# A change to a kernel

A Trainium2 kernel in Tile. Each change is traced through the code before it is run; then its result is given, and at the end why.

## The inputs

From the reference program:

~~~python
D_MODEL = 2048
BATCH = 1
SEQ = 512
DEPTH = 1
N_META = 16
EXPAND = 2
D_MIX = EXPAND * D_MODEL
D_CONV_BR = D_MIX // 2
D_SSD = D_MIX - D_CONV_BR
SSD_HEAD_DIM = 64
SSD_HEADS = D_SSD // SSD_HEAD_DIM
SSD_GROUPS = 8
SSD_HEADS_PER_GROUP = SSD_HEADS // SSD_GROUPS
SSD_STATE = 128
SSD_CONV_WIDTH = 4
SSD_CHUNK = 128
D_XBC = D_SSD + 2 * SSD_GROUPS * SSD_STATE
CONF_WIDTH = 31
D_IN_PROJ = 3 * D_CONV_BR + D_SSD + D_XBC + SSD_HEADS
EPS = 1e-5
kernel_name = "hymba_conformer_ssd_hybrid"
_first_inputs = setup_inputs
_narrow_inputs = setup_inputs
~~~

The reference program's inputs, by name, type and shape:

~~~text
x: float32 [1, 512, 2048]
meta_tokens: float32 [16, 2048]
norm_w: float32 [1, 2048]
w_in: float32 [1, 2048, 12320]
conf_dw_w: float32 [1, 31, 2048]
conf_dw_b: float32 [1, 2048]
conf_ln_g: float32 [1, 2048]
conf_ln_b: float32 [1, 2048]
ssd_conv_w: float32 [1, 4, 4096]
ssd_conv_b: float32 [1, 4096]
dt_bias: float32 [1, 32]
A_log: float32 [1, 32]
D_skip: float32 [1, 32]
ssd_norm_w: float32 [1, 2048]
w_out: float32 [1, 4096, 2048]
final_norm_w: float32 [2048]
~~~

## The kernel

This version passes the check below. Parts that the changes do not touch are left out, as marked.

~~~python
from contextlib import ExitStack
import concourse.bass as bass
import concourse.tile as tile
from concourse import mybir
from concourse.masks import make_identity
from concourse._compat import with_exitstack
F32 = mybir.dt.float32
F32R = mybir.dt.float32r
I32 = mybir.dt.int32
BF16 = mybir.dt.bfloat16
AF = mybir.ActivationFunctionType
ALU = mybir.AluOpType
PSUM = bass.MemoryType.PSUM
DRAM = bass.MemoryType.DRAM
P = 128
D = 2048
KT = D // P
SEQ = 512
META = 16
L = SEQ + META
NA = META + 2 * P
NB = 2 * P
HALVES = ((0, NA), (NA, NB))
GROUPS = 8
HPG = 4
HEADS = GROUPS * HPG
PD = 64
CONVW = 31
EPS = 1e-5
C_VAL, C_GATE, C_SILU, C_Z, C_XS, C_B, C_C, C_DT = (
    0, 2048, 4096, 6144, 8192, 10240, 11264, 12288)
C_END = 12320
DT0 = C_END - P
DTP = C_DT - DT0
NCH = 5
EARLY = 100000
WARM = 84
LAG = 3
class Weights:
    def __init__(self, tc, pool, sources, ahead):
        self.tc, self.nc, self.pool = tc, tc.nc, pool
        self.sources, self.ahead = sources, ahead
        self.ready, self.emitted, self.taken = [], 0, 0
    def load(self, i):
        src = self.sources[i]
        n = src.shape[1]
        raw = self.pool.tile([P, 1024], F32, tag="wraw", bufs=3, name=f"wraw{i}")
        self.nc.sync.dma_start(raw.rearrange("p (k c) -> p k c", k=n), src)
        return raw, n
    def split(self, i, raw, n, engine, parts=1):
        nc = self.nc
        hi = self.pool.tile([P, 1024], F32R, tag="whi", bufs=3, name=f"whi{i}")
        lo = self.pool.tile([P, 1024], F32R, tag="wlo", bufs=3, name=f"wlo{i}")
        for q in range(parts):
            c = slice(q * 1024 // parts, (q + 1) * 1024 // parts)
            nc.scalar.copy(hi[:, c], raw[:, c])
            engine.tensor_sub(lo[:, c], raw[:, c], hi[:, c].bitcast(F32))
        self.ready.append((hi.rearrange("p (k c) -> p k c", k=n),
                           lo.rearrange("p (k c) -> p k c", k=n)))
        self.emitted = i + 1
    def prime(self, count):
        for i in range(self.emitted, min(count, len(self.sources))):
            with self.tc.high_priority(offset=EARLY):
                raw, n = self.load(i)
                self.split(i, raw, n, self.nc.vector)
    def next(self):
        self.prime(self.taken + 1 + self.ahead)
        self.taken += 1
        return self.ready.pop(0)
@with_exitstack
def kernel_body(
# ... lines 72 to 75 left out
    norm_w: bass.AP,
    w_in: bass.AP,
    conf_dw_w: bass.AP,
    conf_dw_b: bass.AP,
# ... lines 80 to 86 left out
    ssd_norm_w: bass.AP,
    w_out: bass.AP,
    final_norm_w: bass.AP,
    out: bass.AP,
):
    nc = tc.nc
    V, S, G, T = nc.vector, nc.scalar, nc.gpsimd, nc.tensor
    def early(offset=2000):
        return tc.high_priority(offset=offset)
    def chan_units(c0):
        return [w_in[0, h * 1024:(h + 1) * 1024, c0:c0 + P].rearrange("(k p) c -> p k c", p=P)
                for h in range(2)]
    def z_units(c0):
        return [w_in[0, q * 512:(q + 1) * 512, c0:c0 + 2 * P].rearrange("(k p) c -> p k c", p=P)
                for q in range(4)]
    KORDER = list(range(16, 32)) + list(range(16))
    def out_units(cb):
        return [w_out[0, KORDER[2 * i] * P:(KORDER[2 * i] + 2) * P,
                      cb * 512:(cb + 1) * 512].rearrange("(k p) c -> p k c", p=P)
                for i in range(16)]
    plan = [("dt", 0)]
    for g in range(GROUPS):
        plan += [("xs", 2 * g), ("xs", 2 * g + 1), ("B", g), ("C", g),
                 ("pair", 2 * g), ("z", g), ("pair", 2 * g + 1)]
    plan += [("cs", j) for j in range(KT)]
    sources = []
    for kind, j in plan:
        if kind == "dt":
            sources += chan_units(DT0)
        elif kind == "xs":
            sources += chan_units(C_XS + P * j)
        elif kind == "B":
            sources += chan_units(C_B + P * j)
        elif kind == "C":
            sources += chan_units(C_C + P * j)
        elif kind == "pair":
            sources += chan_units(C_GATE + P * j) + chan_units(C_VAL + P * j)
        elif kind == "z":
            sources += z_units(C_Z + 2 * P * j)
        else:
            sources += chan_units(C_SILU + P * j)
    for cb in range(4):
        sources += out_units(cb)
    ctx.enter_context(tc.manual_schedule(engines={mybir.EngineType.PE}))
    cp = ctx.enter_context(tc.tile_pool(name="cp", bufs=1, side="left"))
    hnp = ctx.enter_context(tc.tile_pool(name="hnp", bufs=1, side="left"))
    wp = ctx.enter_context(tc.tile_pool(name="wp", bufs=1, side="left"))
    cvp = ctx.enter_context(tc.tile_pool(name="cvp", bufs=1, side="left"))
    dr = ctx.enter_context(tc.tile_pool(name="dr", bufs=1, space=DRAM))
    mmp = ctx.enter_context(tc.tile_pool(name="mmp", bufs=4, space=PSUM))
    smp = ctx.enter_context(tc.tile_pool(name="smp", bufs=4, space=PSUM))
    def mm_bank(name):
        return mmp.tile([P, 512], F32, tag="mm", name=name)
    def sm_bank(name):
        return smp.tile([P, 512], F32, tag="sm", name=name)
    stream = Weights(tc, wp, sources, ahead=3)
    def rsqrt(dst, v, tmp_pool, n, tag):
        y = tmp_pool.tile([P, n], F32, tag=tag + "y", name=tag + "y")
        t = tmp_pool.tile([P, n], F32, tag=tag + "t", name=tag + "t")
        V.tensor_scalar(y.bitcast(I32), v.bitcast(I32), 1, None, op0=ALU.arith_shift_right)
        V.tensor_scalar(y.bitcast(I32), y.bitcast(I32), -1, 0x5F3759DF,
                        op0=ALU.mult, op1=ALU.add)
        for step in range(3):
            V.tensor_mul(t, y, y)
            V.scalar_tensor_tensor(t, t, -0.5, v, op0=ALU.mult, op1=ALU.mult)
            V.scalar_tensor_tensor(dst if step == 2 else y, t, 1.5, y,
                                   op0=ALU.add, op1=ALU.mult)
    ap_stack = ExitStack()
    ap = ap_stack.enter_context(tc.tile_pool(name="ap", bufs=1, side="right"))
    def sqrt_rsqrt(dst, v, root, tmp_pool, n, tag):
        y = tmp_pool.tile([P, n], F32, tag=tag + "y", name=tag + "y")
        t = tmp_pool.tile([P, n], F32, tag=tag + "t", name=tag + "t")
        V.reciprocal(y, root)
        V.tensor_mul(t, y, y)
        V.scalar_tensor_tensor(t, t, -0.5, v, op0=ALU.mult, op1=ALU.mult)
        V.scalar_tensor_tensor(dst, t, 1.5, y, op0=ALU.add, op1=ALU.mult)
    ident = cp.tile([P, P], F32, name="ident")
    make_identity(nc, ident)
    ones = cp.tile([P, P], F32, name="ones")
    G.memset(ones, 1.0)
    tri = ap.tile([P, P], F32, name="tri")
    G.affine_select(tri, ones, pattern=[[1, P]], compare_op=ALU.is_ge, fill=0.0,
                    base=0, channel_multiplier=-1)
    strict = ap.tile([P, P], F32, name="strict")
    G.affine_select(strict, ones, pattern=[[-1, P]], compare_op=ALU.is_ge, fill=0.0,
                    base=-1, channel_multiplier=1)
    m16 = ap.tile([P, 1], F32, name="m16")
    G.affine_select(m16, ones[:, 0:1], pattern=[[0, 1]], compare_op=ALU.is_ge, fill=0.0,
                    base=META - 1, channel_multiplier=-1)
    avg = cp.tile([P, P], F32, name="avg")
    G.memset(avg, 1.0 / D)
    eps = cp.tile([P, 1], F32, name="eps")
    G.memset(eps, EPS)
    cw = ap.tile([P, CONVW * KT], F32, name="cw")
    scw = ap.tile([P, P], F32, name="scw")
    prm = cp.tile([P, 96], F32, name="prm")
    DWB, LNG, LNB, SCB, SNW = 0, 16, 32, 48, 80
    hnh, hnl = [], []
    dtt = ap.tile([P, NCH, HEADS], F32, name="dtt")
    acum = ap.tile([P, NCH, HEADS], F32, name="acum")
    expa = ap.tile([P, NCH, HEADS], F32, name="expa")
    dts = ap.tile([P, NCH, HEADS], F32, name="dts")
    dec = ap.tile([P, NCH, HEADS], F32, name="dec")
    dskip = ap.tile([P, HEADS], F32, name="dskip")
    bias_b = ap.tile([P, HEADS], F32, name="bias_b")
    a_b = ap.tile([P, HEADS], F32, name="a_b")
    acum_d = dr.tile([P, P], F32, name="acum_d")
    yssd_d = dr.tile([KT, P, SEQ], F32, name="yssd_d")
    with tc.tile_pool(name="st", bufs=1, side="right") as st:
        xm = st.tile([META, D], F32, name="xm")
        xt = [st.tile([P, D], F32, name=f"xt{i}") for i in range(4)]
        nwr = st.tile([KT, P], F32, name="nwr")
        pr = st.tile([96, P], F32, name="pr")
        scwr = st.tile([P, P], F32, name="scwr")
        cwr = st.tile([124, 4, P], F32, name="cwr")
        nw = st.tile([P, KT], F32, name="nw")
        warm = st.tile([P, 1], F32, name="warm")
        junk = st.tile([P, D], BF16, name="junk")
        junk2 = st.tile([P, D], BF16, name="junk2")
        ss = st.tile([P, 8], F32, name="ss")
        var = st.tile([P, 5], F32, name="var")
        root = st.tile([P, 5], F32, name="root")
        rs = st.tile([P, 5], F32, name="rs")
        for k in range(KT):
            hnh.append(hnp.tile([P, L], F32R, tag="hn", bufs=2 * KT, name=f"hnh{k}"))
            hnl.append(hnp.tile([P, L], F32R, tag="hn", bufs=2 * KT, name=f"hnl{k}"))
        H, Q3 = D // 2, 3 * D // 4
        def square_act(i, t, rows):
            S.activation(junk[:rows, :t.shape[1]], t, AF.Square, accum_out=ss[:rows, i:i + 1])
        def square_dve(i, t, rows):
            V.tensor_tensor_reduce(out=junk2[:rows, :t.shape[1]], in0=t, in1=t, scale=1.0,
                                   scalar=0.0, op0=ALU.mult, op1=ALU.add,
                                   accum_out=ss[:rows, i:i + 1])
        def rstd_of(i, n):
            c = slice(i, i + n)
            S.activation(root[:, c], ss[:, c], AF.Sqrt, bias=eps, scale=1.0 / D)
            V.tensor_scalar(var[:, c], ss[:, c], 1.0 / D, EPS, op0=ALU.mult, op1=ALU.add)
            sqrt_rsqrt(rs[:, c], var[:, c], root[:, c], st, n, f"sr{i}")
        def scale(engine, t, c0, n, i, rows=P):
            engine.tensor_scalar(t[:, c0:c0 + n], t[:, c0:c0 + n], rs[:rows, i:i + 1], None,
                                 op0=ALU.mult)
        def fill(bank, k, c0, n):
            hi, lo = hnh[k], hnl[k]
            S.activation(hi[:, c0:c0 + n], bank[:, :n], AF.Copy, scale=nw[:, k:k + 1])
            V.scalar_tensor_tensor(lo[:, c0:c0 + n], bank[:, :n], nw[:, k:k + 1],
                                   hi[:, c0:c0 + n].bitcast(F32),
                                   op0=ALU.mult, op1=ALU.subtract)
        def tok_a(k):
            ks = slice(k * P, (k + 1) * P)
            b = sm_bank(f"hta{k}")
            T.transpose(b[:, META:META + P], xt[0][:, ks], ident)
            T.transpose(b[:, META + P:NA], xt[1][:, ks], ident)
            T.transpose(b[:, 0:META], xm[:, ks], ident[:META, :META])
            fill(b, k, 0, NA)
        def tok_b(k):
            ks = slice(k * P, (k + 1) * P)
            b = sm_bank(f"htb{k}")
            T.transpose(b[:, 0:P], xt[2][:, ks], ident)
            T.transpose(b[:, P:2 * P], xt[3][:, ks], ident)
            fill(b, k, NA, NB)
        def three(o, hi, lo, kk, c0, n, first, last):
            T.matmul(o, hi, hnh[kk][:, c0:c0 + n], start=first, stop=False)
            T.matmul(o, hi, hnl[kk][:, c0:c0 + n], start=False, stop=False)
            T.matmul(o, lo, hnh[kk][:, c0:c0 + n], start=False, stop=last)
        dt_banks = [mm_bank(f"dt_{h}") for h in range(2)]
        def dt_step(h, k):
            hi, lo = stream.ready[k // 8]
            c0, n = HALVES[h]
            three(dt_banks[h][:, :n], hi[:, k % 8], lo[:, k % 8], k, c0, n, k == 0, k == KT - 1)
        ENG = mybir.EngineType
        with tc.manual_schedule(engines={ENG.SP, ENG.Activation, ENG.DVE, ENG.Pool}):
            nc.sync.dma_start(xm, meta_tokens)
            nc.sync.dma_start(xt[0], x[0, 0:P])
            nc.sync.dma_start(xt[1][:, :H], x[0, P:2 * P, :H])
            nc.sync.dma_start(xt[1][:, H:], x[0, P:2 * P, H:])
            nc.sync.dma_start(nwr, norm_w[0].rearrange("(j p) -> j p", p=P))
            u0 = stream.load(0)
            u1 = stream.load(1)
            nc.sync.dma_start(xt[2], x[0, 2 * P:3 * P])
            nc.sync.dma_start(xt[3], x[0, 3 * P:4 * P])
            u2 = stream.load(2)
            for r0, src in ((0, conf_dw_b), (16, conf_ln_g), (32, conf_ln_b), (48, ssd_conv_b),
                            (80, ssd_norm_w)):
                n = src.shape[1] // P
                G.dma_start(pr[r0:r0 + n], src[0].rearrange("(j p) -> j p", p=P))
            G.dma_start(scwr, ssd_conv_w[0].rearrange("k (j p) -> (k j) p", p=P))
            V.memset(ss, 0.0)
            S.activation(warm, eps, AF.Sqrt)
            pw = mm_bank("pw")
            pn = sm_bank("pn")
            for i in range(WARM):
                T.transpose(pw[:, 0:P], ident, ident)
            T.transpose(pn[:, 0:KT], nwr, ident[:KT, :KT])
            square_dve(0, xm, META)
            square_act(1, xt[0], P)
            square_act(5, xt[1][:, :H], P)
            rstd_of(0, 2)
            square_act(6, xt[1][:, H:], P)
            scale(V, xm, 0, D, 0, META)
            scale(V, xt[0], 0, H, 1)
            V.tensor_add(ss[:, 2:3], ss[:, 5:6], ss[:, 6:7])
            rstd_of(2, 1)
            scale(V, xt[1], 0, 512, 2)
            S.copy(nw, pn[:, 0:KT])
            stream.split(0, *u0, G, parts=2)
            def late_params():
                G.dma_start(bias_b, dt_bias.to_broadcast([P, HEADS]))
                G.dma_start(a_b, A_log.to_broadcast([P, HEADS]))
                G.dma_start(dskip, D_skip.to_broadcast([P, HEADS]))
                G.dma_start(cwr, conf_dw_w[0].rearrange("k (j p) -> (k j) p", p=P)
                            .rearrange("(q r) p -> r q p", q=4))
            extra = {
                0: lambda: scale(V, xt[1], 512, 512, 2),
                1: lambda: scale(V, xt[0], H, 512, 1),
                2: lambda: stream.split(1, *u1, G),
                3: lambda: scale(V, xt[1], H, 512, 2),
                4: lambda: square_act(5, xt[2][:, :H], P),
                5: lambda: scale(V, xt[0], Q3, 512, 1),
                6: lambda: square_act(6, xt[2][:, H:], P),
                7: lambda: scale(V, xt[1], Q3, 512, 2),
                8: lambda: square_act(7, xt[3][:, :H], P),
                9: lambda: V.tensor_add(ss[:, 3:4], ss[:, 5:6], ss[:, 6:7]),
                10: lambda: (square_act(6, xt[3][:, H:], P), rstd_of(3, 1)),
                11: lambda: scale(V, xt[2], 0, H, 3),
                12: lambda: V.tensor_add(ss[:, 4:5], ss[:, 6:7], ss[:, 7:8]),
                13: lambda: rstd_of(4, 1),
                14: lambda: (scale(V, xt[3], 0, 512, 4), scale(G, xt[3], 512, 512, 4),
                             scale(G, xt[3], H, 512, 4), scale(G, xt[3], Q3, 512, 4)),
                15: lambda: scale(V, xt[2], H, 512, 3),
            }
            for k in range(KT):
                tok_a(k)
                extra[k]()
                if k == 2:
                    late_params()
                if k >= LAG:
                    dt_step(0, k - LAG)
            extra = {
                4: lambda: scale(V, xt[2], Q3, 512, 3),
                8: lambda: stream.split(2, *u2, G),
            }
            for k in range(KT):
                tok_b(k)
                extra.get(k, lambda: None)()
                if k < LAG:
                    dt_step(0, KT - LAG + k)
                else:
                    dt_step(1, k - LAG)
            for k in range(KT - LAG, KT):
                dt_step(1, k)
        stream.next()
        stream.next()
        pp = sm_bank("pp")
        T.transpose(pp[:, 0:96], pr, ident[:96, :96])
        V.tensor_copy(prm, pp[:, 0:96])
        pp2 = sm_bank("pp2")
        T.transpose(pp2[:, 0:P], scwr, ident)
        V.tensor_copy(scw, pp2[:, 0:P])
        pp3 = sm_bank("pp3")
        for q in range(4):
            T.transpose(pp3[:, q * 124:(q + 1) * 124], cwr[:, q], ident[:124, :124])
        V.tensor_scalar(cw, pp3[:, 0:496], 0.5, None, op0=ALU.mult)
        side_work = []
        def tick():
            if side_work:
                try:
                    next(side_work[0])
                except StopIteration:
                    side_work.pop(0)
        def drain():
            while side_work:
                tick()
        def chan_tile(name, halves):
            banks = [mm_bank(f"{name}_{h}") for h in range(len(halves))]
            for u in range(2):
                hi, lo = stream.next()
                for h, (c0, n) in enumerate(halves):
                    for k in range(8):
                        three(banks[h][:, :n], hi[:, k], lo[:, k], 8 * u + k, c0, n,
                              u == 0 and k == 0, u == 1 and k == 7)
                    tick()
            return banks
    starts = [0] + [META + P * c for c in range(4)]
    cv = [None] * KT
    csum = cvp.tile([P, SEQ], F32, tag="cv", bufs=KT + 1, name="csum")
    with tc.tile_pool(name="sp", bufs=1, side="right") as sp:
        def xbc_tile(name, jx, halves=HALVES):
            banks = chan_tile(name, halves)
            pad = sp.tile([P, 3 + L], F32, tag="xpad", bufs=2, name=f"{name}p")
            G.memset(pad[:, 0:3], 0.0)
            with early():
                for (c0, n), b in zip(halves, banks):
                    S.copy(pad[:, 3 + c0:3 + c0 + n], b[:, :n])
            o = sp.tile([P, L], F32, tag="xact", bufs=4, name=f"{name}a")
            f = halves[0][0] and META
            V.tensor_scalar(o[:, f:], pad[:, f:L], scw[:, jx:jx + 1],
                            prm[:, SCB + jx:SCB + jx + 1], op0=ALU.mult, op1=ALU.add)
            for k in range(1, 4):
                V.scalar_tensor_tensor(o[:, f:], pad[:, k + f:k + L],
                                       scw[:, 32 * k + jx:32 * k + jx + 1], o[:, f:],
                                       op0=ALU.mult, op1=ALU.add)
            S.activation(o[:, f:], o[:, f:], AF.Silu)
            return o
        def pair(j):
            gb = chan_tile(f"gt{j}", HALVES)
            th = sp.tile([P, L], F32, tag="th", bufs=1, name=f"th{j}")
            with early():
                for (c0, n), b in zip(HALVES, gb):
                    S.activation(th[:, c0:c0 + n], b[:, :n], AF.Tanh, scale=0.5)
            vb = chan_tile(f"vl{j}", HALVES)
            ub = sp.tile([P, 14 + L], F32, tag="ub", bufs=2, name=f"ub{j}")
            G.memset(ub[:, 0:14], 0.0)
            with early():
                for (c0, n), b in zip(HALVES, vb):
                    V.scalar_tensor_tensor(ub[:, 14 + c0:14 + c0 + n], th[:, c0:c0 + n], 1.0,
                                           b[:, :n], op0=ALU.add, op1=ALU.mult)
            o = cvp.tile([P, SEQ], F32, tag="cv", bufs=KT + 1, name=f"cv{j}")
            V.tensor_scalar(o, ub[:, 0:SEQ], cw[:, j:j + 1], prm[:, DWB + j:DWB + j + 1],
                            op0=ALU.mult, op1=ALU.add)
            for k in range(1, CONVW):
                V.scalar_tensor_tensor(o, ub[:, k:k + SEQ], cw[:, KT * k + j:KT * k + j + 1], o,
                                       op0=ALU.mult, op1=ALU.add)
            cv[j] = o
            if j == 1:
                G.tensor_add(csum, cv[0], cv[1])
            elif j > 1:
                G.tensor_add(csum, csum, o)
        def z_block(g):
            banks = [mm_bank(f"z{g}_{t}") for t in range(4)]
            for u in range(4):
                hi, lo = stream.next()
                for t in range(4):
                    c0 = META + t * P
                    for k in range(4):
                        kk = 4 * u + k
                        first, last = u == 0 and k == 0, u == 3 and k == 3
                        o = banks[t][:, 0:2 * P]
                        T.matmul(o, hnh[kk][:, c0:c0 + P], hi[:, k], start=first, stop=False)
                        T.matmul(o, hnh[kk][:, c0:c0 + P], lo[:, k], start=False, stop=False)
                        T.matmul(o, hnl[kk][:, c0:c0 + P], hi[:, k], start=False, stop=last)
                    if t % 2:
                        tick()
            zs = sp.tile([P, 4, 2 * P], F32, tag="zs", bufs=1, name=f"zs{g}")
            with early():
                for t in range(4):
                    S.activation(zs[:, t], banks[t][:, 0:2 * P], AF.Silu)
            return zs
        def heads(ap, c, g):
            return ap[:, c, HPG * g:HPG * (g + 1)].unsqueeze(2).broadcast_to([P, HPG, PD])
        def hp(ap):
            return ap.rearrange("p (r e) -> p r e", r=HPG)
        def load_abc(g):
            abc = sp.tile([P, 4, HPG * P], F32, tag="abc", bufs=1, name=f"abc{g}")
            nc.sync.dma_start(
                abc, acum_d.rearrange("(o c h) q -> o c h q", o=1, c=4)[:, :, HPG * g:HPG * (g + 1)]
                .rearrange("o c h q -> o c (h q)").to_broadcast([P, 4, HPG * P]))
            return abc
        def ssd(g, abc, xs0, xs1, Bt, Ct, zbox):
            def x_tok(c):
                b = sm_bank(f"xk{g}_{c}")
                for i, xs in enumerate((xs0, xs1)):
                    T.transpose(b[:, i * P:(i + 1) * P], xs[:, starts[c]:starts[c] + P], ident)
                return hp(b[:, 0:2 * P])
            vt = sp.tile([P, 4, 2 * P], F32, tag="vt", bufs=1, name=f"vt{g}")
            xdt, xds, em, prev = {}, {}, {}, {}
            def spread_x(c):
                b = x_tok(c)
                with early():
                    if c < 4:
                        xds[c] = sp.tile([P, 2 * P], F32, tag="xds", bufs=2, name=f"xds{g}_{c}")
                        V.tensor_tensor(hp(xds[c]), b, heads(dts, c, g), ALU.mult)
                    if c > 0:
                        xdt[c] = sp.tile([P, 2 * P], F32, tag="xdt", bufs=3, name=f"xdt{g}_{c}")
# ... lines 460 to 464 left out
            def decay(c):
                with early():
                    e = sp.tile([P, HPG, P], F32, tag="e", bufs=3, name=f"e{g}_{c}")
                    for r in range(HPG):
                        h = HPG * g + r
                        V.tensor_scalar(e[:, r], abc[:, c - 1, r * P:(r + 1) * P],
                                        acum[:, c, h:h + 1], 0.0, op0=ALU.subtract, op1=ALU.min)
                    S.activation(e, e, AF.Exp)
                    V.tensor_tensor(e, e, cbm[:, c - 1].unsqueeze(1).broadcast_to([P, HPG, P]),
                                    ALU.mult)
                em[c] = e
            def state(c):
                b = sm_bank(f"st{g}_{c}")
                T.matmul(b[:, 0:2 * P], btok[:, c * P:(c + 1) * P], xds[c], start=True, stop=True)
                with early():
                    prev[c] = sp.tile([P, 2 * P], F32, tag="prev", bufs=4, name=f"prev{g}_{c}")
                    if c == 0:
                        S.copy(prev[c], b[:, 0:2 * P])
                    else:
                        V.tensor_tensor(hp(prev[c]), hp(prev[c - 1]), heads(dec, c, g), ALU.mult)
                        V.tensor_add(prev[c], prev[c], b[:, 0:2 * P])
            def chunk_y(c):
# ... lines 487 to 493 left out
                with early():
                    V.tensor_add(y, y, yp[:, 0:2 * P])
                    t = sp.tile([P, 2 * P], F32, tag="yt", bufs=2, name=f"yo{g}_{c}")
# ... lines 497 to 501 left out
            btok = sp.tile([P, 4 * P], F32, tag="btok", bufs=1, name=f"btok{g}")
# ... lines 503 to 512 left out
            cbm = sp.tile([P, 4, P], F32, tag="cbm", bufs=1, name=f"cbm{g}")
# ... lines 514 to 544 left out
            while not zbox:
                yield
            zs = zbox[0]
            ssq = sp.tile([P, 4], F32, tag="ssq", bufs=2, name=f"ssq{g}")
            rst = sp.tile([P, 4], F32, tag="rst", bufs=2, name=f"rst{g}")
            with early():
                for c in range(4):
                    V.tensor_mul(vt[:, c], vt[:, c], zs[:, c])
                    sqs = sp.tile([P, 2 * P], F32, tag="yt", bufs=2, name=f"sqs{g}_{c}")
                    S.activation(sqs, vt[:, c], AF.Square, accum_out=ssq[:, c:c + 1])
                V.tensor_scalar(ssq, ssq, 1.0 / (2 * P), EPS, op0=ALU.mult, op1=ALU.add)
                rsqrt(rst, ssq, sp, 4, "gn")
                for c in range(4):
                    V.tensor_scalar(vt[:, c], vt[:, c], rst[:, c:c + 1], None, op0=ALU.mult)
            for _ in range(7):
                yield
            for i in range(2):
                j = 2 * g + i
                yb = sm_bank(f"yt{g}_{i}")
                for c in range(4):
                    T.transpose(yb[:, c * P:(c + 1) * P], vt[:, c, i * P:(i + 1) * P], ident)
                with early():
                    yo = sp.tile([P, SEQ], F32, tag="yo", bufs=2, name=f"yout{j}")
                    S.activation(yo, yb, AF.Copy, scale=prm[:, SNW + j:SNW + j + 1])
                    nc.sync.dma_start(yssd_d[j], yo)
                yield
        def step_sizes():
            n = NCH * HEADS
            t0 = sp.tile([P, 3, NCH, HEADS], F32, tag="e", bufs=3, name="dtw0")
            t1 = sp.tile([P, 3, NCH, HEADS], F32, tag="e", bufs=3, name="dtw1")
            v, u, s = t0[:, 0], t0[:, 1], t0[:, 2]
            s2, dA = t1[:, 0], t1[:, 1]
            flat = "p c h -> p (c h)"
            yield
            tb = [sm_bank("dtb0"), sm_bank("dtb1")]
            for c in range(NCH):
                T.transpose(tb[c // 4][:, (c % 4) * P:(c % 4 + 1) * P],
                            dtr[:, starts[c]:starts[c] + P], ident)
            V.tensor_tensor(v[:, 0:4], tb[0].rearrange("p (c n) -> p c n", c=4)[:, :, DTP:P],
                            bias_b.unsqueeze(1).broadcast_to([P, 4, HEADS]), ALU.add)
            V.tensor_tensor(v[:, 4], tb[1][:, DTP:P], bias_b, ALU.add)
            S.activation(u, v, AF.Abs)
            S.activation(u, u, AF.Exp, scale=-1.0)
            V.tensor_scalar(s, u, 2.0, None, op0=ALU.add)
            V.reciprocal(s, s)
            V.tensor_mul(s, s, u)
            V.tensor_mul(s2, s, s)
            V.tensor_scalar(u, s2, 2.0 / 17.0, 2.0 / 15.0, op0=ALU.mult, op1=ALU.add)
            for q in (13, 11, 9, 7, 5, 3, 1):
                V.tensor_mul(u, u, s2)
                V.tensor_scalar(u, u, 2.0 / q, None, op0=ALU.add)
            V.tensor_mul(u, u, s)
            V.scalar_tensor_tensor(dtt, v, 0.0, u, op0=ALU.max, op1=ALU.add)
            V.tensor_scalar(dtt[:, 0], dtt[:, 0], m16, None, op0=ALU.mult)
            tc.keep_in_program_order(S.activation(a_b, a_b, AF.Exp))
            V.tensor_tensor(dA, dtt, a_b.unsqueeze(1).broadcast_to([P, NCH, HEADS]), ALU.mult)
            V.tensor_scalar(dA, dA, -1.0, None, op0=ALU.mult)
            for _ in range(5):
                yield
            dAf = dA.rearrange(flat)
            pa = sm_bank("pa")
            T.matmul(pa[:, 0:n], tri, dAf, start=True, stop=True)
            T.matmul(pa[:, n:2 * n], strict, dAf, start=True, stop=True)
            T.matmul(pa[:, 2 * n:3 * n], ones, dAf, start=True, stop=True)
            V.tensor_copy(acum.rearrange(flat), pa[:, 0:n])
            S.activation(expa.rearrange(flat), pa[:, 0:n], AF.Exp)
            S.activation(dts.rearrange(flat), pa[:, n:2 * n], AF.Exp)
            S.activation(dec.rearrange(flat), pa[:, 2 * n:3 * n], AF.Exp)
            V.tensor_mul(dts, dts, dtt)
            yield
            pt = sm_bank("pt")
            T.transpose(pt[:, 0:P], acum[:, 1:5].rearrange(flat), ident)
            act = t1[:, 2].rearrange(flat)[:, 0:P]
            V.tensor_copy(act, pt[:, 0:P])
            nc.sync.dma_start(acum_d, act)
        dtr = sp.tile([P, L], F32, tag="th", bufs=1, name="dtr")
        for (c0, n), b in zip(HALVES, dt_banks):
            S.copy(dtr[:, c0:c0 + n], b[:, :n])
        side_work.append(step_sizes())
        for g in range(GROUPS):
            xs0 = xbc_tile(f"xa{g}", 2 * g)
            xs1 = xbc_tile(f"xb{g}", 2 * g + 1)
            Bt = xbc_tile(f"B{g}", 16 + g)
            drain()
            abc = load_abc(g)
            Ct = xbc_tile(f"C{g}", 24 + g, ((META - 4, NA - META + 4), (NA, NB)))
            zbox = []
            side_work.append(ssd(g, abc, xs0, xs1, Bt, Ct, zbox))
            pair(2 * g)
            zbox.append(z_block(g))
            pair(2 * g + 1)
            drain()
    ap_stack.close()
    ysp = ctx.enter_context(tc.tile_pool(name="ysp", bufs=1, side="right"))
    raw = [None] * 32
    yhi, ylo = {}, {}
    def split_y(k):
        hi = hnp.tile([P, L], F32R, tag="hn", bufs=2 * KT, name=f"yh{k}")[:, 0:SEQ]
        S.copy(hi, raw[k])
        if k >= 16:
            lo = ysp.tile([P, SEQ], F32R, tag="ys", bufs=KT + 1, name=f"yl{k}")
        else:
            lo = cvp.tile([P, SEQ], F32R, tag="cv", bufs=KT + 1, name=f"yl{k}")
        V.tensor_sub(lo, raw[k], hi.bitcast(F32))
        yhi[k], ylo[k] = hi, lo
    with tc.tile_pool(name="lp", bufs=1, side="right") as lp:
        for j in range(KT):
            t = ysp.tile([P, SEQ], F32, tag="ys", bufs=KT + 1, name=f"ysr{j}")
            nc.sync.dma_start(t, yssd_d[j])
            raw[16 + j] = t
        paths = {}
        def layer_norm():
            for _ in range(7):
                yield
            mp = sm_bank("mean")
            T.matmul(mp, avg, csum, start=True, stop=True)
            mean = lp.tile([P, SEQ], F32, tag="lb", bufs=2, name="mean_s")
            S.copy(mean, mp)
            qsum = lp.tile([P, SEQ], F32, name="qsum")
            for j in range(KT):
# ... lines 665 to 667 left out
                else:
                    sq = lp.tile([P, SEQ], F32, tag="lsq", bufs=2, name=f"lsq{j}")
# ... lines 670 to 677 left out
            lv = lp.tile([P, 4], F32, name="lv")
            V.tensor_scalar(lv, vp[:, 0:4], EPS, None, op0=ALU.add)
            lr = lp.tile([P, 4], F32, name="lr")
            rsqrt(lr, lv, lp, 4, "ln")
            dg = lp.tile([P, 4, P], F32, tag="lsq", bufs=2, name="dg")
# ... lines 683 to 687 left out
            rstd = lp.tile([P, SEQ], F32, tag="lb", bufs=2, name="rstd_s")
# ... lines 689 to 698 left out
        for j in range(KT):
            b = chan_tile(f"cs{j}", ((META, SEQ),))[0]
            cs = lp.tile([P, SEQ], F32, tag="cs", bufs=10, name=f"css{j}")
# ... lines 702 to 708 left out
    fp = ctx.enter_context(tc.tile_pool(name="fp", bufs=1, side="right"))
    hs = []
    fss = fp.tile([P, 4, 4], F32, name="fss")
    fpart = fp.tile([P, 4], F32, name="fpart")
    fw = fp.tile([P, D], F32, name="fw")
    nc.sync.dma_start(fw, final_norm_w.rearrange("(o c) -> o c", o=1).to_broadcast([P, D]))
    for cb in range(4):
        cs = slice(cb * 512, (cb + 1) * 512)
        if cb < 3:
            ht = fp.tile([P, 4, 512], F32, tag="h", bufs=3, name=f"h{cb}")
# ... lines 719 to 721 left out
        held = []
# ... lines 723 to 740 left out
        if cb == 3:
            h = []
            for t in range(4):
                ht = hnp.tile([P, L], F32, tag="hn", bufs=2 * KT, name=f"h3_{t}")[:, 0:512]
# ... lines 745 to 748 left out
            warm = fp.tile([P, 1], F32, name="warm")
            S.activation(warm, fpart[:, 0:1], AF.Sqrt)
        hs.append(h)
        for t in range(4):
            with early():
                V.tensor_add(h[t], h[t], banks[t])
                sq = fp.tile([P, 512], F32, tag="fsq", bufs=1, name=f"fsq{cb}_{t}")
                S.activation(sq, h[t], AF.Square, accum_out=fss[:, t, cb:cb + 1])
            (V if cb == 3 else G).tensor_mul(h[t], h[t], fw[:, cs])
            if cb == 3:
                fv = fp.tile([P, 1], F32, tag="fv", bufs=2, name=f"fv{t}")
                fr = fp.tile([P, 1], F32, tag="fr", bufs=2, name=f"fr{t}")
                ft = fp.tile([P, 1], F32, tag="ft", bufs=2, name=f"ft{t}")
# ... lines 762 to 772 left out
_INS = ["x", "meta_tokens", "norm_w", "w_in", "conf_dw_w", "conf_dw_b", "conf_ln_g", "conf_ln_b",
        "ssd_conv_w", "ssd_conv_b", "dt_bias", "A_log", "D_skip", "ssd_norm_w", "w_out",
        "final_norm_w"]
_OUTS = [((1, 512, 2048), "float32")]
def kernel(**inputs):
# ... lines 778 to 784 left out
    for name in _INS:
        a = _np.ascontiguousarray(inputs[name])
        arrays[f"in_{name}_dram"] = a
        args.append(nc.dram_tensor(f"in_{name}_dram", a.shape, _mybir.dt.from_np(a.dtype),
                                   kind="ExternalInput").ap())
    for i, (shape, dtype) in enumerate(_OUTS):
        dt = _mybir.dt.from_np(_np.dtype(dtype))
        args.append(nc.dram_tensor(f"out_{i}_dram", shape, dt, kind="ExternalOutput").ap())
# ... lines 793 to 798 left out
~~~

## The check

Each version is built for the chip and then run in the instruction-level simulator with its race detector on. The run must end, and the outputs must be finite and agree with the reference within bounds. A version can fail by a data race, a semaphore race, a deadlock, NaN or inf, wrong values, a read of memory that it has not written, or a refusal by the build. The simulator fills memory that was never written with NaN and refuses most reads of bytes that still belong to an earlier tile. Tile gives a tile its slot at its first write; tiles of one tag take their slots in the order in which the code first writes them, while other ready work may be reordered; a deadlock over slots is found when the kernel is built.

## Change 1, to the kernel above

~~~diff
--- before.py
+++ after.py
@@ -29,9 +29,8 @@
 EPS = 1e-5
 C_VAL, C_GATE, C_SILU, C_Z, C_XS, C_B, C_C, C_DT = (
     0, 2048, 4096, 6144, 8192, 10240, 11264, 12288)
-C_END = 12320
-DT0 = C_END - P
-DTP = C_DT - DT0
+ZW = 2 * P
+ZD = ZW + HEADS
 NCH = 5
 EARLY = 100000
 WARM = 84
@@ -42,21 +41,24 @@
         self.sources, self.ahead = sources, ahead
         self.ready, self.emitted, self.taken = [], 0, 0
     def load(self, i):
-        src = self.sources[i]
-        n = src.shape[1]
-        raw = self.pool.tile([P, 1024], F32, tag="wraw", bufs=3, name=f"wraw{i}")
-        self.nc.sync.dma_start(raw.rearrange("p (k c) -> p k c", k=n), src)
-        return raw, n
-    def split(self, i, raw, n, engine, parts=1):
-        nc = self.nc
-        hi = self.pool.tile([P, 1024], F32R, tag="whi", bufs=3, name=f"whi{i}")
-        lo = self.pool.tile([P, 1024], F32R, tag="wlo", bufs=3, name=f"wlo{i}")
+        k, pieces = self.sources[i]
+        n = sum(p.shape[2] for p in pieces)
+        raw = self.pool.tile([P, 1024], F32, tag="wraw", bufs=3, name=f"wraw{i}")[:, :k * n]
+        view, c0 = raw.rearrange("p (k c) -> p k c", k=k), 0
+        for p in pieces:
+            self.nc.sync.dma_start(view[:, :, c0:c0 + p.shape[2]], p)
+            c0 += p.shape[2]
+        return raw, k
+    def split(self, i, raw, k, engine, parts=1):
+        nc, n = self.nc, raw.shape[1]
+        hi = self.pool.tile([P, 1024], F32R, tag="whi", bufs=3, name=f"whi{i}")[:, :n]
+        lo = self.pool.tile([P, 1024], F32R, tag="wlo", bufs=3, name=f"wlo{i}")[:, :n]
         for q in range(parts):
-            c = slice(q * 1024 // parts, (q + 1) * 1024 // parts)
+            c = slice(q * n // parts, (q + 1) * n // parts)
             nc.scalar.copy(hi[:, c], raw[:, c])
             engine.tensor_sub(lo[:, c], raw[:, c], hi[:, c].bitcast(F32))
-        self.ready.append((hi.rearrange("p (k c) -> p k c", k=n),
-                           lo.rearrange("p (k c) -> p k c", k=n)))
+        self.ready.append((hi.rearrange("p (k c) -> p k c", k=k),
+                           lo.rearrange("p (k c) -> p k c", k=k)))
         self.emitted = i + 1
     def prime(self, count):
         for i in range(self.emitted, min(count, len(self.sources))):
@@ -93,38 +95,29 @@
     V, S, G, T = nc.vector, nc.scalar, nc.gpsimd, nc.tensor
     def early(offset=2000):
         return tc.high_priority(offset=offset)
+    def rows(w, r0, k, c0, n):
+        return w[0, r0:r0 + k * P, c0:c0 + n].rearrange("(k p) c -> p k c", p=P)
     def chan_units(c0):
-        return [w_in[0, h * 1024:(h + 1) * 1024, c0:c0 + P].rearrange("(k p) c -> p k c", p=P)
-                for h in range(2)]
+        return [(8, [rows(w_in, h * 1024, 8, c0, P)]) for h in range(2)]
     def z_units(c0):
-        return [w_in[0, q * 512:(q + 1) * 512, c0:c0 + 2 * P].rearrange("(k p) c -> p k c", p=P)
-                for q in range(4)]
+        return [(4, [rows(w_in, q * 512, 4, c0, ZW)]) for q in range(4)]
+    def first_units():
+        return [(2, [rows(w_in, q * 256, 2, C_Z, ZW), rows(w_in, q * 256, 2, C_DT, HEADS)])
+                for q in range(8)]
     KORDER = list(range(16, 32)) + list(range(16))
     def out_units(cb):
-        return [w_out[0, KORDER[2 * i] * P:(KORDER[2 * i] + 2) * P,
-                      cb * 512:(cb + 1) * 512].rearrange("(k p) c -> p k c", p=P)
-                for i in range(16)]
-    plan = [("dt", 0)]
+        return [(2, [rows(w_out, KORDER[2 * i] * P, 2, cb * 512, 512)]) for i in range(16)]
+    sources = first_units() + first_units()
     for g in range(GROUPS):
-        plan += [("xs", 2 * g), ("xs", 2 * g + 1), ("B", g), ("C", g),
-                 ("pair", 2 * g), ("z", g), ("pair", 2 * g + 1)]
-    plan += [("cs", j) for j in range(KT)]
-    sources = []
-    for kind, j in plan:
-        if kind == "dt":
-            sources += chan_units(DT0)
-        elif kind == "xs":
-            sources += chan_units(C_XS + P * j)
-        elif kind == "B":
-            sources += chan_units(C_B + P * j)
-        elif kind == "C":
-            sources += chan_units(C_C + P * j)
-        elif kind == "pair":
-            sources += chan_units(C_GATE + P * j) + chan_units(C_VAL + P * j)
-        elif kind == "z":
-            sources += z_units(C_Z + 2 * P * j)
-        else:
-            sources += chan_units(C_SILU + P * j)
+        for c0 in (C_XS + ZW * g, C_XS + ZW * g + P, C_B + P * g, C_C + P * g,
+                   C_GATE + ZW * g, C_VAL + ZW * g):
+            sources += chan_units(c0)
+        if g:
+            sources += z_units(C_Z + ZW * g)
+        for c0 in (C_GATE + ZW * g + P, C_VAL + ZW * g + P):
+            sources += chan_units(c0)
+    for j in range(KT):
+        sources += chan_units(C_SILU + P * j)
     for cb in range(4):
         sources += out_units(cb)
     ctx.enter_context(tc.manual_schedule(engines={mybir.EngineType.PE}))
@@ -192,6 +185,7 @@
     a_b = ap.tile([P, HEADS], F32, name="a_b")
     acum_d = dr.tile([P, P], F32, name="acum_d")
     yssd_d = dr.tile([KT, P, SEQ], F32, name="yssd_d")
+    starts = [0] + [META + P * c for c in range(4)]
     with tc.tile_pool(name="st", bufs=1, side="right") as st:
         xm = st.tile([META, D], F32, name="xm")
         xt = [st.tile([P, D], F32, name=f"xt{i}") for i in range(4)]
@@ -248,11 +242,19 @@
             T.matmul(o, hi, hnh[kk][:, c0:c0 + n], start=first, stop=False)
             T.matmul(o, hi, hnl[kk][:, c0:c0 + n], start=False, stop=False)
             T.matmul(o, lo, hnh[kk][:, c0:c0 + n], start=False, stop=last)
-        dt_banks = [mm_bank(f"dt_{h}") for h in range(2)]
-        def dt_step(h, k):
-            hi, lo = stream.ready[k // 8]
-            c0, n = HALVES[h]
-            three(dt_banks[h][:, :n], hi[:, k % 8], lo[:, k % 8], k, c0, n, k == 0, k == KT - 1)
+        zb = {}
+        def z_step(c, k):
+            hi, lo = stream.ready[k // 2 + 8 * (c > 2)]
+            hi, lo = hi[:, k % 2], lo[:, k % 2]
+            if c == 0:
+                o, hi, lo = zb[c][:, 0:HEADS], hi[:, ZW:], lo[:, ZW:]
+            else:
+                o = zb[c][:, 0:ZD]
+            c0 = starts[c]
+            first, last = k == 0, k == KT - 1
+            T.matmul(o, hnh[k][:, c0:c0 + P], hi, start=first, stop=False)
+            T.matmul(o, hnh[k][:, c0:c0 + P], lo, start=False, stop=False)
+            T.matmul(o, hnl[k][:, c0:c0 + P], hi, start=False, stop=last)
         ENG = mybir.EngineType
         with tc.manual_schedule(engines={ENG.SP, ENG.Activation, ENG.DVE, ENG.Pool}):
             nc.sync.dma_start(xm, meta_tokens)
@@ -260,11 +262,14 @@
             nc.sync.dma_start(xt[1][:, :H], x[0, P:2 * P, :H])
             nc.sync.dma_start(xt[1][:, H:], x[0, P:2 * P, H:])
             nc.sync.dma_start(nwr, norm_w[0].rearrange("(j p) -> j p", p=P))
-            u0 = stream.load(0)
-            u1 = stream.load(1)
+            units = {0: stream.load(0), 1: stream.load(1)}
             nc.sync.dma_start(xt[2], x[0, 2 * P:3 * P])
+            units[2] = stream.load(2)
             nc.sync.dma_start(xt[3], x[0, 3 * P:4 * P])
-            u2 = stream.load(2)
+            def split_unit(u, engine):
+                stream.split(u, *units.pop(u), engine)
+                if u + 3 < 16:
+                    units[u + 3] = stream.load(u + 3)
             for r0, src in ((0, conf_dw_b), (16, conf_ln_g), (32, conf_ln_b), (48, ssd_conv_b),
                             (80, ssd_norm_w)):
                 n = src.shape[1] // P
@@ -282,60 +287,63 @@
             square_act(5, xt[1][:, :H], P)
             rstd_of(0, 2)
             square_act(6, xt[1][:, H:], P)
-            scale(V, xm, 0, D, 0, META)
-            scale(V, xt[0], 0, H, 1)
+            scale(V, xm, 0, 256, 0, META)
+            S.copy(nw, pn[:, 0:KT])
+            scale(V, xt[0], 0, 256, 1)
             V.tensor_add(ss[:, 2:3], ss[:, 5:6], ss[:, 6:7])
             rstd_of(2, 1)
-            scale(V, xt[1], 0, 512, 2)
-            S.copy(nw, pn[:, 0:KT])
-            stream.split(0, *u0, G, parts=2)
+            scale(V, xt[1], 0, 256, 2)
+            split_unit(0, G)
+            zb.update({0: sm_bank("z0_0"), 1: mm_bank("z0_1"), 2: mm_bank("z0_2")})
             def late_params():
                 G.dma_start(bias_b, dt_bias.to_broadcast([P, HEADS]))
                 G.dma_start(a_b, A_log.to_broadcast([P, HEADS]))
                 G.dma_start(dskip, D_skip.to_broadcast([P, HEADS]))
                 G.dma_start(cwr, conf_dw_w[0].rearrange("k (j p) -> (k j) p", p=P)
                             .rearrange("(q r) p -> r q p", q=4))
+            def scales(c0, n, last=2):
+                scale(V, xm, c0, n, 0, META)
+                scale(V, xt[0], c0, n, 1)
+                scale(V, xt[1], c0, n, 2)
             extra = {
-                0: lambda: scale(V, xt[1], 512, 512, 2),
-                1: lambda: scale(V, xt[0], H, 512, 1),
-                2: lambda: stream.split(1, *u1, G),
-                3: lambda: scale(V, xt[1], H, 512, 2),
-                4: lambda: square_act(5, xt[2][:, :H], P),
-                5: lambda: scale(V, xt[0], Q3, 512, 1),
-                6: lambda: square_act(6, xt[2][:, H:], P),
-                7: lambda: scale(V, xt[1], Q3, 512, 2),
-                8: lambda: square_act(7, xt[3][:, :H], P),
-                9: lambda: V.tensor_add(ss[:, 3:4], ss[:, 5:6], ss[:, 6:7]),
-                10: lambda: (square_act(6, xt[3][:, H:], P), rstd_of(3, 1)),
+                0: lambda: scales(256, 256),
+                1: lambda: scales(512, 512),
+                2: lambda: square_act(5, xt[2][:, :H], P),
+                3: lambda: square_act(6, xt[2][:, H:], P),
+                4: lambda: scales(H, 512),
+                5: lambda: V.tensor_add(ss[:, 3:4], ss[:, 5:6], ss[:, 6:7]),
+                6: lambda: (square_act(5, xt[3][:, :H], P), rstd_of(3, 1)),
+                7: lambda: square_act(7, xt[3][:, H:], P),
+                8: lambda: scales(Q3, 512),
+                9: lambda: V.tensor_add(ss[:, 4:5], ss[:, 5:6], ss[:, 7:8]),
+                10: lambda: (rstd_of(4, 1), scale(G, xt[3], 0, H, 4), scale(G, xt[3], H, H, 4)),
                 11: lambda: scale(V, xt[2], 0, H, 3),
-                12: lambda: V.tensor_add(ss[:, 4:5], ss[:, 6:7], ss[:, 7:8]),
-                13: lambda: rstd_of(4, 1),
-                14: lambda: (scale(V, xt[3], 0, 512, 4), scale(G, xt[3], 512, 512, 4),
-                             scale(G, xt[3], H, 512, 4), scale(G, xt[3], Q3, 512, 4)),
-                15: lambda: scale(V, xt[2], H, 512, 3),
+                12: lambda: (scale(V, xt[2], H, H, 3), late_params()),
             }
             for k in range(KT):
                 tok_a(k)
-                extra[k]()
-                if k == 2:
-                    late_params()
+                extra.get(k, lambda: None)()
                 if k >= LAG:
-                    dt_step(0, k - LAG)
-            extra = {
-                4: lambda: scale(V, xt[2], Q3, 512, 3),
-                8: lambda: stream.split(2, *u2, G),
-            }
+                    for c in range(3):
+                        z_step(c, k - LAG)
+                if k % 2 == 0 and k // 2 + 1 < 8:
+                    split_unit(k // 2 + 1, G if k < 6 else V)
+                if k >= 13:
+                    tok_b(k - 13)
+            for k in range(KT - LAG, KT):
+                tok_b(k - 10)
+                for c in range(3):
+                    z_step(c, k)
+            zb.update({c: mm_bank(f"z0_{c}") for c in (3, 4)})
+            split_unit(8, V)
             for k in range(KT):
-                tok_b(k)
-                extra.get(k, lambda: None)()
-                if k < LAG:
-                    dt_step(0, KT - LAG + k)
-                else:
-                    dt_step(1, k - LAG)
-            for k in range(KT - LAG, KT):
-                dt_step(1, k)
-        stream.next()
-        stream.next()
+                if k % 2 == 0 and k // 2 + 9 < 16:
+                    split_unit(k // 2 + 9, G if k % 4 else V)
+                if k + 6 < KT:
+                    tok_b(k + 6)
+                for c in (3, 4):
+                    z_step(c, k)
+        stream.ready, stream.taken = [], 16
         pp = sm_bank("pp")
         T.transpose(pp[:, 0:96], pr, ident[:96, :96])
         V.tensor_copy(prm, pp[:, 0:96])
@@ -366,7 +374,6 @@
                               u == 0 and k == 0, u == 1 and k == 7)
                     tick()
             return banks
-    starts = [0] + [META + P * c for c in range(4)]
     cv = [None] * KT
     csum = cvp.tile([P, SEQ], F32, tag="cv", bufs=KT + 1, name="csum")
     with tc.tile_pool(name="sp", bufs=1, side="right") as sp:
@@ -575,14 +582,9 @@
             v, u, s = t0[:, 0], t0[:, 1], t0[:, 2]
             s2, dA = t1[:, 0], t1[:, 1]
             flat = "p c h -> p (c h)"
-            yield
-            tb = [sm_bank("dtb0"), sm_bank("dtb1")]
             for c in range(NCH):
-                T.transpose(tb[c // 4][:, (c % 4) * P:(c % 4 + 1) * P],
-                            dtr[:, starts[c]:starts[c] + P], ident)
-            V.tensor_tensor(v[:, 0:4], tb[0].rearrange("p (c n) -> p c n", c=4)[:, :, DTP:P],
-                            bias_b.unsqueeze(1).broadcast_to([P, 4, HEADS]), ALU.add)
-            V.tensor_tensor(v[:, 4], tb[1][:, DTP:P], bias_b, ALU.add)
+                V.tensor_tensor(v[:, c], zb[c][:, ZW:ZD] if c else zb[c][:, 0:HEADS], bias_b,
+                                ALU.add)
             S.activation(u, v, AF.Abs)
             S.activation(u, u, AF.Exp, scale=-1.0)
             V.tensor_scalar(s, u, 2.0, None, op0=ALU.add)
@@ -617,9 +619,10 @@
             act = t1[:, 2].rearrange(flat)[:, 0:P]
             V.tensor_copy(act, pt[:, 0:P])
             nc.sync.dma_start(acum_d, act)
-        dtr = sp.tile([P, L], F32, tag="th", bufs=1, name="dtr")
-        for (c0, n), b in zip(HALVES, dt_banks):
-            S.copy(dtr[:, c0:c0 + n], b[:, :n])
+        zs0 = sp.tile([P, 4, ZW], F32, tag="zs", bufs=1, name="zs0")
+        with early():
+            for c in range(1, 5):
+                S.activation(zs0[:, c - 1], zb[c][:, 0:ZW], AF.Silu)
         side_work.append(step_sizes())
         for g in range(GROUPS):
             xs0 = xbc_tile(f"xa{g}", 2 * g)
@@ -631,9 +634,10 @@
             zbox = []
             side_work.append(ssd(g, abc, xs0, xs1, Bt, Ct, zbox))
             pair(2 * g)
-            zbox.append(z_block(g))
+            zbox.append(z_block(g) if g else zs0)
             pair(2 * g + 1)
-            drain()
+            if g:
+                drain()
     ap_stack.close()
     ysp = ctx.enter_context(tc.tile_pool(name="ysp", bufs=1, side="right"))
     raw = [None] * 32
~~~

### Trace

1. The hunks, in order.
- Constants: `C_END`, `DT0`, `DTP` go; `ZW = 256` and `ZD = 288` come.
- `Weights`: a source becomes `(k, pieces)`. `raw`, `hi`, `lo` are sliced to `k * n` columns; tags `wraw`, `whi`, `wlo` keep 3 slots of 1024 columns.
- Sources: 16 units of 2 k-tiles by 288 columns (z of group 0 plus dt), the set issued twice. Group 0 loses its z units.
- `starts` moves up.
- `dt_step` becomes `z_step` on `zb[0..4]`: one `sm` bank and four `mm` banks.
- The load order and `split_unit` change.
- The prologue is rescheduled: scales, squares, tok_a, tok_b, late_params.
- `stream.ready, stream.taken = [], 16` replaces two `next()` calls.
- `step_sizes` reads `zb` instead of transposing `dtr`, and loses its first `yield`.
- `zs0` (tag `zs`) replaces `dtr`; group 0 skips `z_block` and its closing `drain()`.

2. Source shapes. `rows(w_in, q * 256, 2, C_Z, ZW)` gives [128, 2, 256] and the dt piece [128, 2, 32], so n = 288 and k * n = 576, within 1024. The dt piece ends at 12288 + 32 = 12320; D_IN_PROJ is 6144 + 2048 + 4096 + 32 = 12320. The two DMAs fill columns 0..255 and 256..287 of each k row, so all 576 columns are written before `split` reads `raw[:, c]`. Other units give 8 x 128, 4 x 256 and 2 x 512, each exactly 1024. No unwritten byte is read.

3. Unit order against consumption. Group g consumes xs 2g, xs 2g+1, B, C, gate and val of 2g, z if g > 0, then gate and val of 2g+1. The new loop lists `C_XS + ZW*g`, `+ P`, B, C, `C_GATE + ZW*g`, `C_VAL + ZW*g`, z under `if g`, and the last two with `+ P`. `zbox.append(z_block(g) if g else zs0)` matches. After the prologue `emitted` is 16 and `taken` 16, so the first `next()` primes units 16..19 and pops unit 16, the first half of xs 0. The stream is aligned.

4. Does `ready` hold the unit each `z_step` wants? The index is `k // 2 + 8 * (c > 2)`. Unit 0 is split before the loop, and units 1..7 at k = 0, 2, ..., 12. First trip: step 0 at k = 3 uses unit 0. Middle: step 6 at k = 9 uses unit 3, split at k = 4. Last: step 15 uses unit 7, split at k = 12. Second loop: unit 8 is split before it, and unit 9 at k = 0 for step 2. Unit 15 is split at k = 12 for steps 14 and 15. The list is always long enough.

5. Could three `whi` slots deadlock, with ACT, DVE, Pool and SP held in program order? Unit u + 3 needs the readers of unit u.
- Unit 3 (k = 4) needs step 1, issued at k = 4 just ahead of `split_unit`.
- Unit 4 (k = 6) needs step 3, issued at k = 6 ahead of it. Unit 7 (k = 12) needs step 9, likewise.
- Unit 8 needs unit 5, steps 10 and 11, done at k = 14. Units 9 and 10 need units 6 and 7, finished in the tail.
- Unit 11 (second loop, k = 4) needs unit 8, steps 0 and 1. Unit 15 (k = 12) needs unit 12, steps 8 and 9.

Every freeing reader stands earlier in program order. `wraw` too: `units[u + 3] = stream.load(u + 3)` follows the split of u. No cycle.

6. Scaling before the transposes. 256 columns are scaled before the loop, for tok_a(0) and tok_a(1). `scales(256, 256)` after tok_a(0) serves 2 and 3; `scales(512, 512)` after tok_a(1) serves 4..7. `scales(H, 512)` after tok_a(4) serves 8..11, and `scales(Q3, 512)` after tok_a(8) serves 12..15. The squares of xt[0], xt[1] and xm precede their scales. `S.copy(nw, ...)` precedes the first `fill`.

7. The `ss` columns. Is column 5 overwritten too soon? xt[2] uses 5 and 6, summed at extra 5; xt[3] rewrites 5 at extra 6 and uses 7. The sum `ss[:, 5:6] + ss[:, 7:8]` at extra 9 is xt[3]'s. `rstd_of(4, 1)` at 10 precedes both scales of xt[3], 0..1023 and 1024..2047. xt[2]'s two halves are scaled at 11 and 12. tok_b(0) comes at k = 13. Each value is in place.

8. tok_b coverage: k = 13..15 give 0..2, the tail gives 3..5, and the second loop gives 6..15 at k = 0..9. Step k of banks 3 and 4 needs columns 272..527 of `hnh[k]`; tok_b runs six ahead. Banks 0..2 reach column 272 at most, which is NA, so tok_a suffices.

9. PSUM. The `mm` tag serves `pw`, z0_1, z0_2, z0_3, z0_4; the fifth takes the slot of `pw`, finished long before. In `sm`, z0_0 is first written at k = 3 and keeps a slot; three remain for the `ht` and `pp` tiles, each released by its fill or copy. Slots come from a free pool, so the long holder blocks nobody. An output of 288 fp32 is 1152 bytes, below the 2 KiB bank the Trainium skill's PSUM page sets as a matmul's limit. Each group owns a bank, so one `start=True` clears no other's bits.

10. Now all four `mm` banks are full when xa0 begins, and the dt reads are traced only at the first `tick()`, after xa0_0's matmuls. Does PE wait for a reader that waits for PE? The readers are ACT's `S.activation(zs0...)` and DVE's `V.tensor_tensor(v[:, c], ...)`. Their inputs are `zb`, `bias_b` (DMA at extra 12) and slots in `sp`. Those slots need the end of `st`, whose last PE readers, the `pp3` transposes, precede xa0. ACT and DVE are outside manual order here. The readers can run while PE waits, so this closes.

11. The new reads. `zb[c][:, ZW:ZD]` plus `bias_b` has one PSUM input on VectorE, which the skill's PSUM page permits. ACT reads columns 0..255 of the same bank while DVE reads 256..287. That page counts even two reads as a collision, but Tile serializes accesses by two engines to one bank of a tensor. Chunk 0 uses `0:HEADS` of a 32-column output, as `z_step` writes it. Its rows are tokens 0..127, as before, with `m16` masking those past 15.

12. Group 0 without its `drain()`. ssd(0) runs on under xa1 and xb1. The `xact` tag has 4 slots, so xa1's output waits for the readers of one of group 0's four tiles, which may stand later on PE. Does PE block before them? xa1 and xb1 take four `mm` banks, copied into two `xpad` slots freed by B0 and C0. B1 takes the banks xa1 freed by that copy. B1's own copy waits for xa1's convolution, but no later PE work before `drain()` needs those banks. The printed ssd code uses `sm` banks. ssd(0) is finished before `load_abc(1)` and C1, so `abc` and `vt` are not contended. Parts of `ssd` are left out; the verdict does not guess at them.

13. `zs` has one slot: zs0 is read by ssd(0), which drains before z_block(1). Its `zs0[:, c - 1]` holds tokens `starts[c]`, the same as t = c - 1 in `z_block`. The loop `while not zbox` ends, because `zbox` is filled before `pair(1)`.

14. Weighing. No fault was followed to failure. The riskiest new access is the `mm` bank reuse by xa0 while step_sizes still has to read dt; it closes on those DVE reads depending only on earlier PE work. Second is the undrained ssd(0) against `xact`. The forecast is a pass, with slot deadlock as the remaining risk.

Verdict before the run: it passes the check (chance of passing: 80 in 100).

### Result

The version passed the check.

## Why change 1 passed

A near version deadlocked:

~~~text
DeadlockException: Deadlock detected!
Tile z0_4_672 (needed by I-695, InstMatmult from kernel.py::255) is waiting for a slot of tag 'mm' of pool 'mmp' (bufs=4); all of that tag's slots are held by z0_0_307, z0_1_308, z0_2_309, z0_3_671.
Tile wraw13_713 (needed by I-714, InstDMACopy from kernel.py::49) is waiting for a slot of tag 'wraw' of pool 'wp' (bufs=3); all of that tag's slots are held by wraw10_557, wraw11_677, wraw12_684.
If the tiles on a line above must be live at the same time, raise bufs= for their tag or give some of them another tag.
  line 797, in kernel: with _tile.TileContext(nc) as tc:
~~~

From that version to this one:

~~~diff
--- before.py
+++ after.py
@@ -295,5 +295,5 @@
             scale(V, xt[1], 0, 256, 2)
             split_unit(0, G)
-            zb.update({c: mm_bank(f"z0_{c}") for c in range(3)})
+            zb.update({0: sm_bank("z0_0"), 1: mm_bank("z0_1"), 2: mm_bank("z0_2")})
             def late_params():
                 G.dma_start(bias_b, dt_bias.to_broadcast([P, HEADS]))
@@ -324,9 +324,9 @@
                 tok_a(k)
                 extra.get(k, lambda: None)()
-                if k % 2 == 0 and k // 2 + 1 < 8:
-                    split_unit(k // 2 + 1, G if k < 6 else V)
                 if k >= LAG:
                     for c in range(3):
                         z_step(c, k - LAG)
+                if k % 2 == 0 and k // 2 + 1 < 8:
+                    split_unit(k // 2 + 1, G if k < 6 else V)
                 if k >= 13:
                     tok_b(k - 13)
~~~

The version holds because only four of the five long-lived `z_step` accumulators use `mm`, which has `bufs=4`. `zb.update({0: sm_bank("z0_0"), 1: mm_bank("z0_1"), 2: mm_bank("z0_2")})` puts the fifth in `sm`. The `mm` tiles are then `pw`, z0_1, z0_2, z0_3 and z0_4. The last takes the slot of `pw`, whose 84 warm-up transposes are over. Holding z0_0 leaves `sm` three slots for the transpose tiles, each released by its fill or copy.

The near version put all five in `mm`. The other hunk, which moves `split_unit` behind `z_step`, is not what the message reports: it names no `whi` or `wlo` tile, and z0_4 is first written after that loop. The message matches the bank count: z0_4_672 waits while z0_0_307, z0_1_308, z0_2_309 and z0_3_671 hold every slot. Their first readers, the `zs0` activations and the bias adds of `step_sizes`, come after the prologue. They write `sp` tiles, which likely need the space of `st`. The last PE reads of `st`, the `pp3` transposes, stand behind z0_4's matmuls in PE's manual order.

The wraw13_713 line is likely a consequence: with PE stopped, the later fills on ACT wait, and with them the split that would free a `wraw` slot.

The deciding rule comes from code and message: tiles of one tag that are live together may not outnumber its `bufs`.

The trace in hindsight. The forecast was right. Step 9 decided it: it lists every `mm` tile, five with `pw`, finds `pw` finished before the fifth, and places z0_0 in `sm` with three slots left. Step 10 closed the neighbouring risk, `xa0` needing a bank while the dt reads are still ahead.



Step 12 rests partly on left-out `ssd` lines and says so. The pass settles its `xact` doubt and the slot-deadlock risk kept open in step 14, as far as the build and the simulator go. The bank sharing of step 11 was clean in the simulator; no chip run is shown.

To carry over. When accumulators are kept in PSUM across a manually ordered stretch, count the tiles of each tag that are live together against its `bufs`, and check whether the reads that free them depend on work queued behind the blocked matmul.
